# Attention value outputs handled two chunks at a time across both halves of one PSUM bank, with paired eviction and low-part subtraction

A Trainium2 kernel in raw Bass, reviewed for correctness before it was run.

## The reference

~~~python
import jax, jax.numpy as jnp
from jax import lax
import numpy as np
D_MODEL = 1024
BATCH = 1
SEQ = 256
DEPTH = 2
CHUNK = 64
HEAD_DIM = 64
N_Q_HEADS = D_MODEL // HEAD_DIM
GQA_GROUP = 8
N_KV_HEADS = N_Q_HEADS // GQA_GROUP
WINDOW = 128
WIN_CHUNKS = WINDOW // CHUNK
ROPE_THETA = 10000.0
CONV_CHANNELS = D_MODEL
CONV_WIDTH = 31
D_FF = 2816
FFN_CONV_WIDTH = 3
EPS = 1e-5
NEG_INF = -1e30
ATTN_W = N_Q_HEADS * HEAD_DIM
KV_W = N_KV_HEADS * HEAD_DIM
IN_PROJ = ATTN_W + 2 * KV_W + 2 * CONV_CHANNELS + 2 * D_MODEL
SPLITS = (ATTN_W, ATTN_W + KV_W, ATTN_W + 2 * KV_W, ATTN_W + 2 * KV_W + 2 * CONV_CHANNELS)
kernel_name = 'hybrid_swa_sink_conformer_conv_convffn'
def rmsnorm(x, g):
    xf = x.astype(jnp.float32)
    y = xf * lax.rsqrt(jnp.mean(xf * xf, axis=-1, keepdims=True) + EPS)
    return (y * g.astype(jnp.float32)).astype(x.dtype)
def layernorm(x, g, b):
    xf = x.astype(jnp.float32)
    mu = jnp.mean(xf, axis=-1, keepdims=True)
    xc = xf - mu
    y = xc * lax.rsqrt(jnp.mean(xc * xc, axis=-1, keepdims=True) + EPS)
    return (y * g.astype(jnp.float32) + b.astype(jnp.float32)).astype(x.dtype)
def rope_tables(positions):
    inv_freq = ROPE_THETA ** (-jnp.arange(0, HEAD_DIM, 2, dtype=jnp.float32) / HEAD_DIM)
    ang = positions.astype(jnp.float32)[..., None] * inv_freq
    return jnp.cos(ang), jnp.sin(ang)
def apply_rope(t, cos, sin):
    tf = t.astype(jnp.float32)
    t1, t2 = jnp.split(tf, 2, axis=-1)
    c = cos[:, :, None, :]
    s = sin[:, :, None, :]
    return jnp.concatenate([t1 * c - t2 * s, t2 * c + t1 * s], axis=-1).astype(t.dtype)
def causal_dwconv(x, w, b):
    k = w.shape[0]
    y = lax.conv_general_dilated(
        x, w[:, None, :].astype(x.dtype), window_strides=(1,), padding=[(k - 1, 0)],
        dimension_numbers=('NWC', 'WIO', 'NWC'), feature_group_count=x.shape[-1])
    return y + b
def _shift_chunks(t, o):
    if o == 0:
        return t
    pad = jnp.zeros_like(t[:, :o])
    return jnp.concatenate([pad, t[:, :-o]], axis=1)
def sliding_window_sink_attention(q, k, v, sinks):
    B, S = q.shape[0], q.shape[1]
    n_chunks = S // CHUNK
    offsets = list(range(WIN_CHUNKS - 1, -1, -1))
    qc = q.reshape(B, n_chunks, CHUNK, N_KV_HEADS, GQA_GROUP, HEAD_DIM)
    kc = k.reshape(B, n_chunks, CHUNK, N_KV_HEADS, HEAD_DIM)
    vc = v.reshape(B, n_chunks, CHUNK, N_KV_HEADS, HEAD_DIM)
    kb = jnp.concatenate([_shift_chunks(kc, o) for o in offsets], axis=2)
    vb = jnp.concatenate([_shift_chunks(vc, o) for o in offsets], axis=2)
    scale = HEAD_DIM ** -0.5
    s = jnp.einsum('bcqkgd,bcjkd->bckgqj', qc, kb).astype(jnp.float32) * scale
    key_chunk_off = jnp.repeat(jnp.array(offsets, dtype=jnp.int32), CHUNK)
    valid = (jnp.arange(n_chunks, dtype=jnp.int32)[:, None] - key_chunk_off[None, :]) >= 0
    s = jnp.where(valid[None, :, None, None, None, :], s, NEG_INF)
    sink = sinks.astype(jnp.float32).reshape(N_KV_HEADS, GQA_GROUP)[None, None, :, :, None, None]
    m = jnp.maximum(jnp.max(s, axis=-1, keepdims=True), sink)
    p = jnp.exp(s - m)
    denom = jnp.sum(p, axis=-1, keepdims=True) + jnp.exp(sink - m)
    probs = (p / denom).astype(v.dtype)
    o = jnp.einsum('bckgqj,bcjkd->bcqkgd', probs, vb)
    return o.reshape(B, S, ATTN_W)
def setup_inputs(seed: int = 0) -> dict:
    key = jax.random.key(seed)
    ks = jax.random.split(key, 20)
    f32 = jnp.float32
    def nrm(k, shape, scale):
        return jax.random.normal(k, shape, f32) * scale
    x = jax.random.normal(ks[0], (BATCH, SEQ, D_MODEL), f32)
    stream_offset = jax.random.randint(ks[1], (BATCH,), 0, 64, dtype=jnp.int32) * CHUNK
    positions = stream_offset[:, None] + jnp.arange(SEQ, dtype=jnp.int32)[None, :]
    return {
        'x': x,
        'positions': positions,
        'attn_norm_g': 1.0 + nrm(ks[2], (DEPTH, D_MODEL), 0.02),
        'w_in': nrm(ks[3], (DEPTH, D_MODEL, IN_PROJ), D_MODEL ** -0.5),
        'attn_sinks': nrm(ks[4], (DEPTH, N_Q_HEADS), 0.5),
        'w_attn_o': nrm(ks[5], (DEPTH, ATTN_W, D_MODEL), ATTN_W ** -0.5),
        'conv_dw_w': nrm(ks[6], (DEPTH, CONV_WIDTH, CONV_CHANNELS), CONV_WIDTH ** -0.5),
        'conv_dw_b': nrm(ks[7], (DEPTH, CONV_CHANNELS), 0.02),
        'conv_ln_g': 1.0 + nrm(ks[8], (DEPTH, CONV_CHANNELS), 0.02),
        'conv_ln_b': nrm(ks[9], (DEPTH, CONV_CHANNELS), 0.02),
        'w_conv_o': nrm(ks[10], (DEPTH, CONV_CHANNELS, D_MODEL), CONV_CHANNELS ** -0.5),
        'w_out': nrm(ks[11], (DEPTH, D_MODEL, D_MODEL), D_MODEL ** -0.5),
        'ffn_norm_g': 1.0 + nrm(ks[12], (DEPTH, D_MODEL), 0.02),
        'w_ffn_up': nrm(ks[13], (DEPTH, D_MODEL, 2 * D_FF), D_MODEL ** -0.5),
        'ffn_dw_w': nrm(ks[14], (DEPTH, FFN_CONV_WIDTH, 2 * D_FF), FFN_CONV_WIDTH ** -0.5),
        'ffn_dw_b': nrm(ks[15], (DEPTH, 2 * D_FF), 0.02),
        'w_ffn_down': nrm(ks[16], (DEPTH, D_FF, D_MODEL), D_FF ** -0.5),
        'final_norm_g': 1.0 + nrm(ks[17], (D_MODEL,), 0.02),
    }
def reference(x, positions, attn_norm_g, w_in, attn_sinks, w_attn_o, conv_dw_w, conv_dw_b,
              conv_ln_g, conv_ln_b, w_conv_o, w_out, ffn_norm_g, w_ffn_up, ffn_dw_w,
              ffn_dw_b, w_ffn_down, final_norm_g):
    B, S = x.shape[0], x.shape[1]
    cos, sin = rope_tables(positions)
    for l in range(DEPTH):
        h = rmsnorm(x, attn_norm_g[l])
        proj = h @ w_in[l]
        q, k, v, conv_in, gate_logits = jnp.split(proj, SPLITS, axis=-1)
        q = apply_rope(q.reshape(B, S, N_Q_HEADS, HEAD_DIM), cos, sin)
        k = apply_rope(k.reshape(B, S, N_KV_HEADS, HEAD_DIM), cos, sin)
        v = v.reshape(B, S, N_KV_HEADS, HEAD_DIM)
        y_attn = sliding_window_sink_attention(q, k, v, attn_sinks[l]) @ w_attn_o[l]
        ca, cb = jnp.split(conv_in, 2, axis=-1)
        u = ca * jax.nn.sigmoid(cb)
        u = causal_dwconv(u, conv_dw_w[l], conv_dw_b[l])
        u = jax.nn.silu(layernorm(u, conv_ln_g[l], conv_ln_b[l]))
        y_conv = u @ w_conv_o[l]
        g_attn, g_conv = jnp.split(gate_logits, 2, axis=-1)
        merged = jax.nn.sigmoid(g_attn) * y_attn + jax.nn.sigmoid(g_conv) * y_conv
        x = x + merged @ w_out[l]
        h = rmsnorm(x, ffn_norm_g[l])
        up = causal_dwconv(h @ w_ffn_up[l], ffn_dw_w[l], ffn_dw_b[l])
        gt, val = jnp.split(up, 2, axis=-1)
        x = x + (jax.nn.silu(gt) * val) @ w_ffn_down[l]
    return rmsnorm(x, final_norm_g)
_drawn_inputs = setup_inputs
def setup_inputs(seed=0):
    import zlib
    import numpy as np
    out = dict(_drawn_inputs(seed))
    spreads = {}
    factors = {'attn_norm_g': 4.548,
     'attn_sinks': 8.0,
     'conv_dw_b': 2.673,
     'conv_ln_g': 4.945,
     'conv_ln_b': 5.633,
     'ffn_norm_g': 2.891,
     'ffn_dw_b': 2.8,
     'final_norm_g': 2.871}
    for name, (base, spread) in spreads.items():
        noise = np.random.default_rng([zlib.crc32(name.encode()), seed]).standard_normal(out[name].shape)
        drawn = base * np.exp(spread * noise) if base else spread * noise
        out[name] = __import__('jax').numpy.asarray(drawn.astype(out[name].dtype))
    for name, factor in factors.items():
        out[name] = (out[name] * factor).astype(out[name].dtype)
    return out
~~~

## The kernel before

This version passed the check below.

Parts that the change does not touch are left out, as marked.

~~~python
import concourse.bass as bass
from concourse import mybir
from contextlib import ExitStack
DEPTH, D_MODEL, SEQ = 2, 1024, 256
CHUNK, HEAD_DIM, N_HEADS, N_KV = 64, 64, 16, 2
CONV_WIDTH, D_FF = 31, 2816
THETA, EPS = 10000.0, 1e-5
P = 128
NT = D_MODEL // P
T = SEQ
FT = D_FF // P
N_CHUNKS = SEQ // CHUNK
N_PAIRS = N_HEADS // 2
GROUPS = N_CHUNKS * N_KV
GROUP_PAIRS = N_PAIRS // N_KV
BLOCKS = 16
UNIT = BLOCKS * P
RING = 3
U_GLU, U_KV, U_Q, U_GATE = 0, 8, 9, 13
U_AO, U_CO, U_OUT, U_FFN = 21, 25, 29, 33
FFN_STEPS = FT // 2
UNITS = U_FFN + 3 * FFN_STEPS
PIECES = 4
PIECE = UNIT // PIECES
UNSCALED = RING
PIECE_LOADS = ((0, 1, 2, 2), (0, 0, 2, 2), (0, 0, 0, 0))
WARMUPS = 13
QUARTER = P // 4
USES = UNITS // RING
DOWN_BANKS, DOWN_PAIRS = (2, 0, 1, 2, 0, 1, 2, 1), (0, 0, 0, 1, 1, 2, 2, 3)
WIDE = 3
PA_G, PA_CB, PA_LG, PA_LB, PA_FG = 0, 8, 16, 24, 32
PA_CW = 40
PA_SINK = PA_CW + NT * CONV_WIDTH
PA_FW = PA_SINK + N_PAIRS
NPAR = PA_FW + 2 * FT * 4
C_FREQ, C_EPS, C_HALFPI, C_GAIN, C_ID = 0, 1, 2, 4, 20
NCONST, NEARLY = 148, 20
TAPS = CONV_WIDTH
CONV_PAIRS, POOL_TILE, LAST_TILE = ((0, 1), (3, 4), (5, 6)), 2, 7
FIRST_TAPS = (TAPS + 1) // 2
CONV_STEPS = TAPS * len(CONV_PAIRS) + FIRST_TAPS
CONV_BOUNDS = ((37, 42, 47, 51, 51), (39, 45, 51, 55, 59))
CONV_DONE = (2 * TAPS, 4 * TAPS, 6 * TAPS, 2 * CONV_STEPS)
PRODUCT_BUFFERS = 3
PRODUCT_UNITS = (7, 8, 9, 10, 11, 12, 14, 16, 17, 18, 19, 20, 21, 22)
PRODUCTS = (TAPS + 1) // 2
ADDITIONS = PRODUCTS - 1
assert len(PRODUCT_UNITS) == PRODUCTS - 2
ROUNDING = 1.5 * 2.0 ** 23
PI_BELOW = 3.1415925
ANGLE_SCALES = (2 ** 20, 2 ** 10, 1)
TABLE_STEPS = 3 + 5 * len(ANGLE_SCALES)
# ... lines 54 to 61 left out
def hybrid_encoder(nc, x_in, pos_in, const_in, par_in, gf_in, w_in, y_out):
    f32, f32r, i32 = mybir.dt.float32, mybir.dt.float32r, mybir.dt.int32
    ALU, ACT, AX = mybir.AluOpType, mybir.ActivationFunctionType, mybir.AxisListType
    ctx = ExitStack()
    with ctx:
        def sb(name, shape, dt=f32):
            return ctx.enter_context(nc.sbuf_tensor(name, shape, dt))
        def pb(name):
            return ctx.enter_context(nc.psum_tensor(name, [P, 2, T], f32))
        def sem(name):
            return ctx.enter_context(nc.semaphore(name))
# ... lines 73 to 99 left out
        vwin = sb("vwin", [P, N_CHUNKS, P])
        probs = [sb(f"probs{i}", [P, GROUP_PAIRS, P]) for i in range(2)]
        probsT = [sb(f"probsT{i}", [P, GROUP_PAIRS, P]) for i in range(2)]
        top = sb("top", [P, GROUPS, GROUP_PAIRS, 2])
        less_top = sb("less_top", [P, GROUPS, GROUP_PAIRS, 2])
        mass = sb("mass", [P, GROUPS, GROUP_PAIRS, 2])
        whole, rstd = sb("whole", [P, GROUPS, GROUP_PAIRS]), sb("rstd", [P, T])
        rope_a = gate[:, 1, 4:6, :]
        f_both = [both[:, n, :, :] for both in (o_both, h_both) for n in range(NT)]
        f_more = sb("f_more", [P, 4, 2, T], f32r)
        f_both += [both[:, n, :, :] for both, n in [(f_more, n) for n in range(4)] + [(u_both, 6), (u_both, 7)]]
        f_rows = [tile.rearrange("p a t -> p (a t)") for tile in f_both]
        pos_i, turns = probs[0][:, 0:2, :].bitcast(i32), probsT[0][:, 2:4, :]
        ang, aabs = gate[:, 0, 0, :], gate[:, 0, 1, :]
        mean_parts = kvraw[:, 0, :]
        four = ctx.enter_context(nc.psum_tensor("four", [P, 4, 2, T], f32))
        pu = [four[:, s, :, :] for s in range(RING)]
        ps = [pb(f"ps{i}") for i in range(2)]
        pt, po, pc = pb("pt"), four[:, 3, :, :], pb("pc")
        banks = [four[:, 2:4, :, :], four[:, 0:2, :, :]]
        sums, lows = [pair[:, :, 0, :] for pair in banks], [pair[:, :, 1, :] for pair in banks]
        low_copies = [kr, kvraw]
        co_out = [sums[i % 2] if i < WIDE else four[:, 0, :, :] for i in range(4)]
        down = [ps[0], ps[1], pt, pc]
        four_rows = [four[:, n, :, :].rearrange("p a t -> p (a t)") for n in range(4)]
        down_rows = [four_rows[n] for n in (2, 0, 3, 1)]
        up, parts = [ps[0], ps[1]], [pt, pc]
        x_rows = gate[:, 0, :, :].rearrange("p n t -> p (n t)").rearrange("p (a c) -> p a c", a=2)
        gains = gate[:, 1, 0:4, :].rearrange("p (b n) t -> p b (n t)", b=2)
        square_rows = [tile[:, :, :].rearrange("p a t -> p (a t)") for tile in (kvraw, kr, vwin, probs[0])]
        row_sums, row_parts = sb("row_sums", [P, 4]), sb("row_parts", [P, 2])
        row_logs, row_roots = sb("row_logs", [P, 2]), sb("row_roots", [P, 2])
        angles = ps[0][:, 0, :]
        swish = [pt, pc]
        fold = [h32[:, n, :] for n in range(2)]
        outputs = po[:, 0, :].rearrange("p (b t) -> p b t", b=GROUP_PAIRS)
        raw_in = [sem(f"raw_in{s}") for s in range(RING)]
        piece_in = [[sem(f"piece_in{s}_{p}") for p in range(PIECES)] for s in range(RING)]
        hi_ready = [sem(f"hi_ready{s}") for s in range(RING)]
        lo_ready = [sem(f"lo_ready{s}") for s in range(RING)]
        unit_done = [sem(f"unit_done{s}") for s in range(RING)]
        x_in_s = [sem(f"x_in{p}") for p in range(NT // 2)]
        c_in, matrices_in, pos_s, gf_in_s = sem("const_in"), sem("matrices_in"), sem("pos_in"), sem("gf_in")
        par_in_s = [sem(f"par_in{l}") for l in range(DEPTH)]
        x_copied, folded = sem("x_copied"), sem("folded")
        squares_added = sem("squares_added")
        copied, x_kept, glu_scaled, abs_ready = sem("copied"), sem("x_kept"), sem("glu_scaled"), sem("abs_ready")
        first_added, half_low = sem("first_added"), sem("half_low")
        setup, table, act_table = sem("setup"), sem("table"), sem("act_table")
        par_ready, pad_zero = sem("par_ready"), sem("pad_zero")
        quarters_done, quarters_kept = sem("quarters_done"), sem("quarters_kept")
        up_low, up_sum = sem("up_low"), sem("up_sum")
        x_moved, rows_turned, rows_added = sem("x_moved"), sem("rows_turned"), sem("rows_added")
        row_sum, row_part, row_log, row_root = sem("row_sum"), sem("row_part"), sem("row_log"), sem("row_root")
# ... lines 154 to 160 left out
        s_done, mx_step, exp_done, den_step, p_ready = sem("s_done"), sem("mx_step"), sem("exp_done"), sem("den_step"), sem("p_ready")
        tr_done, pt_ready, pv_done, oh_ready, ol_ready = sem("tr_done"), sem("pt_ready"), sem("pv_done"), sem("oh_ready"), sem("ol_ready")
        xc_ready, t_ready, silu_ready, uh_ready, ul_ready = sem("xc_ready"), sem("t_ready"), sem("silu_ready"), sem("uh_ready"), sem("ul_ready")
        gate_ready, m_step = sem("gate_ready"), sem("m_step")
# ... lines 165 to 195 left out
        def _(sp):
            def load_unit(s, at):
                sp.dma_start(raw[s][:, :], w_in[at, :, :].rearrange("a p n -> p (a n)")).then_inc(raw_in[s], 16)
            def load_pieces(s, first, last):
                at = slice(first * PIECE, last * PIECE)
                sp.dma_start(raw[s][:, at], w_in[s:s + 1, :, at].rearrange("a p n -> p (a n)")).then_inc(piece_in[s][first], 16)
            def load_x(first, last):
                at = slice(2 * first, 2 * last)
                sp.dma_start(x[:, at, :], x_in[:, at, :]).then_inc(x_in_s[first], 16)
            load_x(0, 1)
            load_pieces(0, 0, 1)
# ... lines 207 to 228 left out
        def _(pool):
# ... lines 230 to 232 left out
            def split_low(s, n):
                pool.wait_ge(hi_ready[s], hi_count(n))
                nc.gpsimd.tensor_tensor(wlo[s][:, :], raw[s][:, :], whi[s][:, :].bitcast(f32), ALU.subtract).then_inc(lo_ready[s], 1)
            def split_low_in_halves():
                pool.wait_ge(hi_ready[0], hi_count(1))
                for at, ready in ((slice(0, UNIT // 2), half_low), (slice(UNIT // 2, UNIT), lo_ready[0])):
                    nc.gpsimd.tensor_tensor(wlo[0][:, at], raw[0][:, at], whi[0][:, at].bitcast(f32), ALU.subtract).then_inc(ready, 1)
            def add_products(l, n):
                pool.wait_ge(tap_products, l * PRODUCTS + n + 2)
# ... lines 242 to 251 left out
            for s in range(RING):
                for p in range(PIECES):
                    at = slice(p * PIECE, (p + 1) * PIECE)
                    pool.wait_ge(hi_ready[s], p + 1)
                    nc.gpsimd.tensor_tensor(wlo[s][:, at], raw[s][:, at], whi[s][:, at].bitcast(f32), ALU.subtract).then_inc(lo_ready[s], 1)
            for l in range(DEPTH):
                for r in range(1, U_FFN // RING):
# ... lines 259 to 274 left out
        def _(act):
            A = nc.scalar.activation
            act.dma_start(const[:, 0:NEARLY], const_in[:, 0:NEARLY]).then_inc(c_in, 16)
            def split_high(l, s, n):
                act.wait_ge(raw_in[s], (l * USES + n) * 16)
                act.wait_ge(unit_done[s], l * USES + n)
                A(whi[s][:, :], raw[s][:, :], ACT.Copy).then_inc(hi_ready[s], 1)
            def next_high(l, u):
                if u + RING < UNITS:
# ... lines 284 to 307 left out
            def high_piece(s, p):
                at = slice(p * PIECE, (p + 1) * PIECE)
                act.wait_ge(piece_in[s][PIECE_LOADS[s][p]], 16)
                A(whi[s][:, at], raw[s][:, at], ACT.Copy).then_inc(hi_ready[s], 1)
            def load_roots():
                act.preload_act_table_set("natural_log_exp_and_others")
# ... lines 314 to 318 left out
            def keep_quarters(bank, n):
                act.wait_ge(quarters_done, n)
                A(mean_parts, bank, ACT.Copy).then_inc(quarters_kept, 1)
            def gained_high(l, p, src):
                for t in (2 * p, 2 * p + 1):
                    gain = const[:, C_GAIN + l * NT + t:C_GAIN + l * NT + t + 1]
                    last = A(uh[:, t, :], src[:, t % 2, :], ACT.Copy, scale=gain)
                last.then_inc(uh_ready, 1)
            def high_pair(high, ready, before, p, src):
                act.wait_ge(h32_ready, before + 2 * p + 2)
                A(high[:, 2 * p:2 * p + 2, :], src, ACT.Copy).then_inc(ready, 1)
            def square(p):
                A(po[:, :, :] if p == 0 else sq[:, 2 * p:2 * p + 2, :], x[:, 2 * p:2 * p + 2, :], ACT.Square).then_inc(sq_ready, 1)
            load_roots()
            act.wait_ge(c_in, 16)
# ... lines 334 to 356 left out
            for l in range(DEPTH):
                par = par_all[:, l * NPAR:(l + 1) * NPAR]
                for i in range(NT):
# ... lines 360 to 367 left out
                    if i == 1:
# ... lines 369 to 373 left out
                        taps = par[:, PA_CW:PA_CW + NT * CONV_WIDTH]
                        A(taps, taps, ACT.Copy, scale=0.5).then_inc(par_ready, 1)
                    if i > 1:
                        next_high(l, u)
                    if i == 3 and l == 0:
                        act.dma_start(par_all[:, NPAR:2 * NPAR], par_in[:, NPAR:2 * NPAR]).then_inc(par_in_s[1], 16)
                    if i == 2:
                        for pairs in (top, less_top):
                            for g in range(N_KV):
# ... lines 383 to 386 left out
                                A(swapped[0:64], both[64:128], ACT.Copy)
                                A(swapped[64:128], both[0:64], ACT.Copy).then_inc(par_ready, 1)
                def swap_halves(n, src, tiles, scale):
                    if n:
# ... lines 391 to 404 left out
                if l == 0:
                    next_high(l, u)
                swap_halves(0, pu[u % RING][:, 0:1, :], 1, HEAD_DIM ** -0.5)
                A(kvraw[:, 1, :], pu[u % RING][:, 1, :], ACT.Copy).then_inc(kv_raw, 1)
                if l > 0:
                    next_high(l, u)
                for i in range(4):
                    u = U_Q + i
                    act.wait_ge(unit_done[u % RING], finished(l, u))
                    if l == 0:
                        next_high(l, u)
                    swap_halves(1 + i, pu[u % RING][:, :, :], 2, 1.0)
                    if i == 1:
                        act.wait_ge(vt_done, l + 1)
                        A(vwin[0:CHUNK, 0, :], po[0:CHUNK, 0, 0:P], ACT.Copy).then_inc(v_ready, 1)
                        A(vwin[:, 1:N_CHUNKS, :], po[:, :, :].rearrange("p a (b t) -> p (a b) t", t=P)[:, 1:N_CHUNKS, :], ACT.Copy).then_inc(v_ready, 1)
                    if l > 0:
                        next_high(l, u)
                def evict_transposed(n):
                    act.wait_ge(tr_done, l * GROUPS + n + 1)
                    A(probsT[n % 2][:, :, :], pt[:, :, :].rearrange("p a (b t) -> p (a b) t", t=P), ACT.Copy).then_inc(pt_ready, 1)
                def high_of_o(n):
                    c, g = n % N_CHUNKS, n // N_CHUNKS
                    act.wait_ge(pv_done, l * GROUPS + n + 1)
                    A(oh[:, 4 * g:4 * g + 4, CHUNK * c:CHUNK * c + CHUNK], outputs, ACT.Copy).then_inc(oh_ready, 1)
                def exps(n):
                    keys = CHUNK if n % N_CHUNKS == 0 else P
                    g = n // N_CHUNKS
                    act.wait_ge(mx_step, (l * GROUPS + n) * 3 + 3)
                    scores = ps[n % 2][:, :, :].rearrange("p a (b t) -> p (a b) t", t=P)
                    A(mass[:, n, :, 0], mass[:, n, :, 0], ACT.Exp)
                    for j in range(GROUP_PAIRS):
                        last = A(probs[n % 2][:, j, 0:keys], scores[:, j, 0:keys], ACT.Exp,
                                 bias=less_top[:, n, j, 0:1], accum_out=mass[:, n, j, 1:2])
                    last.then_inc(exp_done, 1)
                def probabilities(n):
                    keys = CHUNK if n % N_CHUNKS == 0 else P
                    act.wait_ge(den_step, (l * GROUPS + n) * 2 + 2)
                    for j in range(GROUP_PAIRS):
                        pr = probs[n % 2][:, j, 0:keys]
                        last = A(pr, pr, ACT.Copy, scale=whole[:, n, j:j + 1])
                    last.then_inc(p_ready, 1)
                for i in range(NT):
                    u = U_GATE + i
                    if i >= 1:
                        evict_transposed(i - 1)
                    if l > 0 or i > 1:
                        exps(i)
                    elif i == 0:
                        exps(0)
                        exps(1)
                    if i >= 2:
                        high_of_o(i - 2)
                    probabilities(i)
                    if i == 4:
                        act.wait_ge(rope_done, l * 10 + 10)
                    act.wait_ge(unit_done[u % RING], finished(l, u))
                    A(gate[:, :, i, :], pu[u % RING][:, :, :], ACT.Tanh, scale=0.5).then_inc(gate_ready, 1)
                    next_high(l, u)
                evict_transposed(GROUPS - 1)
                high_of_o(GROUPS - 2)
                high_of_o(GROUPS - 1)
                keep_quarters(ps[0][:, 1, :], l * 1 + 1)
                next_high(l, U_AO)
                for p in range(NT // 2):
                    act.wait_ge(xc_ready, l * 4 + p + 1)
                    A(pc[:, :, :] if p == 0 else sq[:, 2 * p:2 * p + 2, :], cv[:, 2 * p:2 * p + 2, :], ACT.Square).then_inc(sq_ready, 1)
                next_high(l, U_AO + 1)
                load_roots()
                inverse_root(ps[1][:, 0, :], l * 4 + 3, l * 3 + 2, ps[1][:, 1, :])
                for p in range(NT // 2):
# ... lines 476 to 485 left out
                def keep_low(i, u):
                    act.wait_ge(unit_done[u % RING], finished(l, u))
                    A(low_copies[i % 2][:, :, :], lows[i % 2], ACT.Copy).then_inc(up_low, 1)
                for i in range(4):
                    if i < WIDE:
                        keep_low(i, U_CO + i)
                    act.wait_ge(m_step, l * 12 + 4 + 2 * i + 2)
                    A(hh[:, 2 * i:2 * i + 2, :], co_out[i], ACT.Copy, scale=0.5).then_inc(hh_ready, 1)
                    next_high(l, U_CO + i)
                if l == DEPTH - 1:
# ... lines 496 to 516 left out
                def hidden_high(i):
                    act.wait_ge(f_ready, k0 + i + 1)
                    A(f_both[i][:, 0, :], parts[i % 2][:, 1, :], ACT.Copy).then_inc(fh_ready, 1)
                for i in range(FT):
                    keep_low(i, U_FFN + i)
# ... lines 522 to 530 left out
                def next_input(p):
                    act.wait_ge(x_ready, l * 8 + 4 + p + 1)
                    A(po[:, :, :] if p == 0 else sq[:, 2 * p:2 * p + 2, :], down[p][:, :, :], ACT.Square).then_inc(sq_ready, 1)
                    gained_high(l + 1, p, down[p][:, :, :])
                def move_quarters(i):
# ... lines 536 to 573 left out
            act.wait_ge(y_gained, 1)
            A(y_rows[:, 3, :], down_rows[3], ACT.Copy, scale=row_roots[:, 1:2]).then_inc(y_last, 1)
            act.wait_ge(y_last, 1)
            act.dma_start(y_out[:, 3, :], y_rows[:, 3, :]).then_inc(y_out_s, 16)
        @block.vector
        def _(dve):
            V = nc.vector
            V.memset(vwin[CHUNK:P, 0, :], 0.0).then_inc(setup, 1)
            done = [0]
            def step(instruction):
# ... lines 584 to 599 left out
            def normalise(l):
                dve.wait_ge(rstd_ready, l * 3 + 1)
                def low(p):
                    dve.wait_ge(hh_ready, l * 8 + p + 1)
                    V.tensor_tensor(hl[:, 2 * p:2 * p + 2, :], down[p][:, :, :],
                                    hh[:, 2 * p:2 * p + 2, :].bitcast(f32), ALU.subtract).then_inc(hl_ready, 1)
                scale_glu(l, 0)
                scale_glu(l, 1)
# ... lines 608 to 628 left out
            def add_squares_of(l, p):
                dve.wait_ge(sq_ready, l * 12 + p + 1)
                if p > 1:
                    dve.wait_ge(first_added, l * 5 + 1)
                V.tensor_tensor(po[:, :, :], sq[:, 2 * p:2 * p + 2, :], po[:, :, :], ALU.add).then_inc(first_added, 1)
            def fold_first_squares(l):
                dve.wait_ge(sq_ready, l * 12 + 4)
                dve.wait_ge(first_added, l * 5 + 2)
                V.tensor_tensor(fold[0], sq[:, 7, :], po[:, 1, :], ALU.add).then_inc(first_added, 1)
                V.tensor_tensor(po[:, 0, :], sq[:, 6, :], po[:, 0, :], ALU.add).then_inc(first_added, 1)
                dve.wait_ge(first_added, l * 5 + 4)
                V.tensor_tensor(fold[1], fold[0], po[:, 0, :], ALU.add).then_inc(first_added, 1)
            dve.wait_ge(c_in, 16)
            for p in range(NT // 2):
# ... lines 643 to 655 left out
            for l in range(DEPTH):
# ... lines 657 to 715 left out
                def maxima(n):
                    keys = CHUNK if n % N_CHUNKS == 0 else P
                    scores = ps[n % 2][:, :, :].rearrange("p a (b t) -> p (a b) t", t=P)[:, :, 0:keys]
                    first = (l * GROUPS + n) * 3
# ... lines 720 to 726 left out
                dve.wait_ge(kv_raw, l + 1)
                rotate(0, pu[U_KV % RING][:, 0:1, :], 1, HEAD_DIM ** -0.5, [(slice(64 * g, 64 * g + 64), kr[64 * odd:64 * odd + 64, g:g + 1, :]) for g in range(N_KV) for odd in range(2)])
                conv(bounds[0], bounds[1])
                for i in range(4):
                    rotate(1 + i, pu[(U_Q + i) % RING][:, :, :], 2, 1.0, [(slice(0, P), qr[:, 2 * i:2 * i + 2, :])])
                    if i < 3:
                        conv(bounds[i + 1], bounds[i + 2])
                    if l == 0 and i == 2:
                        dve.wait_ge(par_ready, 5)
                        maxima(0)
                        maxima(1)
                def denominators(n):
                    keys = CHUNK if n % N_CHUNKS == 0 else P
                    first = (l * GROUPS + n) * 2
                    dve.wait_ge(exp_done, l * GROUPS + n + 1)
                    V.tensor_reduce(whole[:, n, :], mass[:, n, :, :], AX.X, ALU.add).then_inc(den_step, 1)
                    dve.wait_ge(den_step, first + 1)
                    if keys < P:
                        V.memset(probs[n % 2][:, :, keys:P], 0.0)
                    V.reciprocal(whole[:, n, :], whole[:, n, :]).then_inc(den_step, 1)
                def low_of_o(n):
                    c, g = n % N_CHUNKS, n // N_CHUNKS
                    dve.wait_ge(oh_ready, l * GROUPS + n + 1)
                    at = (slice(0, P), slice(4 * g, 4 * g + 4), slice(CHUNK * c, CHUNK * c + CHUNK))
                    V.tensor_tensor(ol[at], outputs, oh[at].bitcast(f32), ALU.subtract).then_inc(ol_ready, 1)
                dve.wait_ge(par_ready, l * 5 + 5)
                step_now = bounds[-1]
                if l == 0:
                    conv(step_now, step_now + 1)
                    denominators(0)
                    conv(step_now + 1, step_now + 6)
                    denominators(1)
                    conv(step_now + 6, step_now + 17)
                    step_now += 17
                for i in range(2 if l == 0 else 0, GROUPS):
                    taps = (4, 3) if i < CONV_STEPS - bounds[-1] - 6 * GROUPS else (3, 3)
                    if l == 0:
                        taps = (4, 3) if i < GROUPS - 1 else (3, 3)
                    maxima(i)
                    conv(step_now, step_now + taps[0])
                    denominators(i)
                    if i >= 2:
                        low_of_o(i - 2)
                    conv(step_now + taps[0], step_now + sum(taps))
                    step_now += sum(taps)
                low_of_o(GROUPS - 2)
                low_of_o(GROUPS - 1)
                def merge_attention(i):
                    u = U_AO + i
                    dve.wait_ge(gate_ready, l * NT + NT)
                    dve.wait_ge(unit_done[u % RING], finished(l, u))
                    g0 = gate[:, 0, 2 * i:2 * i + 2, :]
                    V.scalar_tensor_tensor(g0, g0, 1.0, pu[u % RING][:, :, :], ALU.add, ALU.mult).then_inc(m_step, 1)
                assert step_now == CONV_STEPS
                dve.wait_ge(stat_done, l * 4 + 2)
                for p in range(NT // 2):
                    c2 = cv[:, 2 * p:2 * p + 2, :]
                    V.tensor_tensor(c2, c2, ps[0][:, 0, :].unsqueeze(1).to_broadcast([P, 2, T]), ALU.subtract).then_inc(xc_ready, 1)
                for p in (1, 2):
                    dve.wait_ge(sq_ready, l * 12 + 4 + p + 1)
                    if p > 1:
# ... lines 788 to 802 left out
                for p in range(NT // 2):
# ... lines 804 to 806 left out
                    V.tensor_tensor(ul[:, 2 * p:2 * p + 2, :], swish[p % 2][:, :, :], uh[:, 2 * p:2 * p + 2, :].bitcast(f32),
                                    ALU.subtract).then_inc(ul_ready, 1)
                    if p == 1:
                        merge_attention(2)
                merge_attention(3)
                dve.wait_ge(ul_ready, l * 12 + 8)
                for i in range(4):
# ... lines 814 to 825 left out
                    V.scalar_tensor_tensor(hl[:, 2 * i:2 * i + 2, :], y, 0.5, hh[:, 2 * i:2 * i + 2, :].bitcast(f32),
                                           ALU.mult, ALU.subtract).then_inc(hl_ready, 1)
                def input_low(i):
                    y = co_out[i]
# ... lines 830 to 889 left out
                def hidden_low(i):
                    dve.wait_ge(fh_ready, k0 + i + 1)
                    V.tensor_tensor(f_both[i][:, 1, :], parts[i % 2][:, 1, :], f_both[i][:, 0, :].bitcast(f32),
                                    ALU.subtract).then_inc(fl_ready, 1)
                for i in range(FT):
                    scale_up(i)
# ... lines 896 to 947 left out
        def _(pe):
            MM = nc.tensor.matmul
# ... lines 950 to 1016 left out
            for l in range(DEPTH):
# ... lines 1018 to 1021 left out
                def in_pairs(u, hi, lo, ready):
# ... lines 1023 to 1026 left out
                    paired_unit(s, hi, lo, ready, {})
                def parts_ready(high, high_before, low, low_before):
                    def ready(p):
                        pe.wait_ge(high, high_before + p + 1)
                        pe.wait_ge(low, low_before + p + 1)
                    return ready
                def scores(n):
                    g = n // N_CHUNKS
                    pe.wait_ge(rope_done, l * 10 + (6 if g == 0 else 10))
                    if n:
                        pe.wait_ge(exp_done, l * GROUPS + n)
                    for j in range(GROUP_PAIRS):
                        for m in (n, n + 1):
                            c = m % N_CHUNKS
                            keys, queries = slice(max(c - 1, 0) * CHUNK, (c + 1) * CHUNK), slice(CHUNK * c, CHUNK * c + CHUNK)
                            bank = ps[m % 2][:, :, :].rearrange("p a (b t) -> p (a b) t", t=P)
                            for odd in range(2):
                                rows, to = slice(64 * odd, 64 * odd + 64), slice(64 * (odd ^ (m % 2)), 64 * (odd ^ (m % 2)) + 64)
                                last = MM(bank[to, j, 0:keys.stop - keys.start], qr[rows, GROUP_PAIRS * g + j, queries],
                                          kr[rows, g, keys], start=True, stop=True)
                    last.then_inc(s_done, 2)
                def transpose_probs(n):
                    pe.wait_ge(p_ready, l * GROUPS + n + 1)
                    pe.wait_ge(rope_done, l * 10 + 10)
                    if n:
                        pe.wait_ge(pt_ready, l * GROUPS + n)
                    bank = pt[:, :, :].rearrange("p a (b t) -> p (a b) t", t=P)
                    for j in range(GROUP_PAIRS):
                        last = nc.tensor.transpose(bank[:, j, :], probs[n % 2][:, j, :], ident)
                    last.then_inc(tr_done, 1)
                def values(n):
                    c, g = n % N_CHUNKS, n // N_CHUNKS
                    pe.wait_ge(v_ready, l * 2 + 2)
                    pe.wait_ge(pt_ready, l * GROUPS + n + 1)
                    if n:
                        pe.wait_ge(ol_ready, l * GROUPS + n)
                    for odd in range(2):
                        rows, queries = slice(64 * odd, 64 * odd + 64), slice(CHUNK * (odd ^ (n % 2)), CHUNK * (odd ^ (n % 2)) + CHUNK)
                        last = MM(outputs[rows, :, :], vwin[:, c, HEAD_DIM * g:HEAD_DIM * g + HEAD_DIM],
                                  probsT[n % 2][:, :, queries], start=True, stop=True)
                    last.then_inc(pv_done, 1)
                def convolved(p):
                    return conv_step, l * 2 * CONV_STEPS + CONV_DONE[p]
                def squared(n):
                    return sq_ready, l * 12 + n
                h_ready = parts_ready(hh_ready, l * 8, hl_ready, l * 8)
                def unscaled_parts(p):
                    pe.wait_ge(uh_ready, l * 12 + p + 1)
                    pe.wait_ge(ul_ready, l * 12 + p + 1)
                def first_total():
                    pe.wait_ge(first_added, l * 5 + 5)
                    MM(po[:, 0, :], ones[:, :], fold[1], start=True, stop=True, skip_group_check=True).then_inc(stat_done, 1)
                if l == 0:
                    unit_by_parts(U_GLU, uh, ul, uh_ready, ul_ready)
                    unit_by_parts(U_GLU + 1, uh, ul, uh_ready, ul_ready, first_total)
                    pe.wait_ge(table, 7)
                    unit_by_parts(U_GLU + 2, uh, ul, uh_ready, ul_ready)
                else:
                    pe.wait_ge(x_ready, (l - 1) * 8 + 7)
# ... lines 1086 to 1108 left out
                windows = po[:, :, :].rearrange("p a (b t) -> p (a b) t", t=P)
                for c in range(1, N_CHUNKS):
                    nc.tensor.transpose(windows[:, c, :], kvraw[:, 1, CHUNK * (c - 1):CHUNK * (c + 1)], ident)
                nc.tensor.transpose(windows[0:CHUNK, 0, :], kvraw[:, 1, 0:CHUNK], ident).then_inc(vt_done, 1)
                for i in range(4):
                    if i < 3:
# ... lines 1115 to 1118 left out
                def group_half(i, group):
                    s, n = (U_AO + i) % RING, uses(l, U_AO + i)
                    if group == 0:
                        pe.wait_ge(*result_read(l, U_AO + i - RING))
                        pe.wait_ge(hi_ready[s], hi_count(n))
                        pe.wait_ge(lo_ready[s], lo_count(s, n))
                        pe.wait_ge(oh_ready, l * GROUPS + N_CHUNKS)
                        pe.wait_ge(ol_ready, l * GROUPS + N_CHUNKS)
                    else:
                        pe.wait_ge(oh_ready, l * GROUPS + GROUPS)
                        pe.wait_ge(ol_ready, l * GROUPS + GROUPS)
                    for m in range(2):
                        for k in range(GROUP_PAIRS * group, GROUP_PAIRS * (group + 1)):
                            last = product(pu[s][:, m, :], s, 2 * k + m, oh[:, k, :], ol[:, k, :],
                                           k == 0 and m == 0, k == NT - 1, True)
                    if group == 1:
                        last.then_inc(unit_done[s], 1)
                for i in range(GROUPS):
                    if i + 1 < GROUPS:
                        standard(U_GATE + i + 1, hh, hl, None, {(1, 0): lambda: scores(i + 1)} if i % 2 else {})
                    else:
                        group_half(0, 0)
                    if i == GROUPS - 1:
                        values(i - 1)
                    transpose_probs(i)
                    if 0 < i < GROUPS - 1:
                        values(i - 1)
                group_half(1, 0)
                values(GROUPS - 1)
                pe.wait_ge(exp_done, l * GROUPS + GROUPS - 1)
                pe.wait_ge(pool_conv, l + 1)
                sum_quarters(ps[0][:, 1, :], cv, range(0, 4), False, *convolved(1))
                sum_quarters(ps[0][:, 1, :], cv, range(4, 8), True, *convolved(3))
                group_half(0, 1)
                add_quarters(ps[0][:, 0, :], l * 1 + 1, True, True)
                group_half(1, 1)
                def sum_variance():
                    pe.wait_ge(squares_added, l * 5 + 5)
                    MM(ps[1][:, 0, :], ones[:, :], fold[1], start=True, stop=True, skip_group_check=True).then_inc(stat_done, 1)
                standard(U_AO + 2, oh, ol, None, {
                    (1, 2): sum_variance})
                standard(U_AO + 3, oh, ol)
                u_parts = parts_ready(uh_ready, l * 12 + 4, ul_ready, l * 12 + 4)
                merged = parts_ready(hh_ready, l * 8 + 4, hl_ready, l * 8 + 4)
                scaled = parts_ready(uh_ready, l * 12 + 8, ul_ready, l * 12 + 8)
                def high_products(u, to, both, ks, m):
                    for k in ks:
                        w = slice((2 * k + m) * P, (2 * k + m + 1) * P)
                        MM(to[:, m, :, :].rearrange("p a t -> p (a t)"), whi[u % RING][:, w], both[:, k, :, :].rearrange("p a t -> p (a t)"),
                           start=(k == 0), stop=False, skip_group_check=True)
                def low_products(u, to, both, ks, m):
                    for k in ks:
                        w = slice((2 * k + m) * P, (2 * k + m + 1) * P)
                        last = MM(to[:, m, 1, :], wlo[u % RING][:, w], both[:, k, 0, :], start=False, stop=(k == NT - 1), skip_group_check=True)
                    return last
                def wide_unit(u, to, both):
                    pe.wait_ge(hi_ready[u % RING], hi_count(uses(l, u)))
                    for m in range(2):
                        high_products(u, to, both, range(NT), m)
                        if m == 0:
                            pe.wait_ge(lo_ready[u % RING], lo_count(u % RING, uses(l, u)))
                        last = low_products(u, to, both, range(NT), m)
                    last.then_inc(unit_done[u % RING], 1)
                def wide_in_pairs(u, to, both, ready):
                    pe.wait_ge(hi_ready[u % RING], hi_count(uses(l, u)))
                    pe.wait_ge(lo_ready[u % RING], lo_count(u % RING, uses(l, u)))
# ... lines 1185 to 1209 left out
                pe.wait_ge(folded, l * 5 + 5)
                MM(ps[0][:, 0, :], ones[:, :], fold[1], start=True, stop=True, skip_group_check=True).then_inc(stat_done, 1)
                pe.wait_ge(x_copied, l * 4 + 4)
                wide_unit(U_FFN + 1, banks[1], u_both)
# ... lines 1214 to 1280 left out
def kernel(**inputs):
# ... lines 1282 to 1339 left out
    args = [nc.dram_tensor("in_" + n, v.shape, mybir.dt.from_np(v.dtype), kind="ExternalInput").ap() for n, v in arrays.items()]
    out = nc.dram_tensor("out_y", (P, 2 * SEQ // P, D_MODEL // 2), mybir.dt.float32, kind="ExternalOutput").ap()
# ... lines 1342 to 1346 left out
~~~

## The change

The attention output of each chunk-and-group step used only half of the `po` bank, and each step needed its own ScalarE copy to `oh` and VectorE subtraction into `ol`. The change lets even steps write the first half of the bank and odd steps the second. The first six steps then leave in three paired copies and three paired subtractions, which removes instructions and cross-engine waits. The last two steps keep the single form, so that the tail of the phase still overlaps with the output projection.

~~~diff
--- before.py
+++ after.py
@@ -131,9 +131,10 @@
         row_logs, row_roots = sb("row_logs", [P, 2]), sb("row_roots", [P, 2])
         angles = ps[0][:, 0, :]
         swish = [pt, pc]
         fold = [h32[:, n, :] for n in range(2)]
-        outputs = po[:, 0, :].rearrange("p (b t) -> p b t", b=GROUP_PAIRS)
+        outputs = [po[:, a, :].rearrange("p (b t) -> p b t", b=GROUP_PAIRS) for a in range(2)]
+        output_pair = po[:, :, :].rearrange("p a (b t) -> p a b t", b=GROUP_PAIRS)
         raw_in = [sem(f"raw_in{s}") for s in range(RING)]
         piece_in = [[sem(f"piece_in{s}_{p}") for p in range(PIECES)] for s in range(RING)]
         hi_ready = [sem(f"hi_ready{s}") for s in range(RING)]
         lo_ready = [sem(f"lo_ready{s}") for s in range(RING)]
@@ -425,9 +426,14 @@
                     A(probsT[n % 2][:, :, :], pt[:, :, :].rearrange("p a (b t) -> p (a b) t", t=P), ACT.Copy).then_inc(pt_ready, 1)
                 def high_of_o(n):
                     c, g = n % N_CHUNKS, n // N_CHUNKS
                     act.wait_ge(pv_done, l * GROUPS + n + 1)
-                    A(oh[:, 4 * g:4 * g + 4, CHUNK * c:CHUNK * c + CHUNK], outputs, ACT.Copy).then_inc(oh_ready, 1)
+                    A(oh[:, 4 * g:4 * g + 4, CHUNK * c:CHUNK * c + CHUNK], outputs[n % 2], ACT.Copy).then_inc(oh_ready, 1)
+                def high_of_both(n):
+                    c, g = n % N_CHUNKS, n // N_CHUNKS
+                    act.wait_ge(pv_done, l * GROUPS + n + 2)
+                    both = oh[:, 4 * g:4 * g + 4, CHUNK * c:CHUNK * c + 2 * CHUNK].rearrange("p b (a t) -> p a b t", a=2)
+                    A(both, output_pair, ACT.Copy).then_inc(oh_ready, 2)
                 def exps(n):
                     keys = CHUNK if n % N_CHUNKS == 0 else P
                     g = n // N_CHUNKS
                     act.wait_ge(mx_step, (l * GROUPS + n) * 3 + 3)
@@ -452,10 +458,10 @@
                         exps(i)
                     elif i == 0:
                         exps(0)
                         exps(1)
-                    if i >= 2:
-                        high_of_o(i - 2)
+                    if i % 2 and i >= 3:
+                        high_of_both(i - 3)
                     probabilities(i)
                     if i == 4:
                         act.wait_ge(rope_done, l * 10 + 10)
                     act.wait_ge(unit_done[u % RING], finished(l, u))
@@ -747,9 +753,15 @@
                 def low_of_o(n):
                     c, g = n % N_CHUNKS, n // N_CHUNKS
                     dve.wait_ge(oh_ready, l * GROUPS + n + 1)
                     at = (slice(0, P), slice(4 * g, 4 * g + 4), slice(CHUNK * c, CHUNK * c + CHUNK))
-                    V.tensor_tensor(ol[at], outputs, oh[at].bitcast(f32), ALU.subtract).then_inc(ol_ready, 1)
+                    V.tensor_tensor(ol[at], outputs[n % 2], oh[at].bitcast(f32), ALU.subtract).then_inc(ol_ready, 1)
+                def low_of_both(n):
+                    c, g = n % N_CHUNKS, n // N_CHUNKS
+                    dve.wait_ge(oh_ready, l * GROUPS + n + 2)
+                    at = (slice(0, P), slice(4 * g, 4 * g + 4), slice(CHUNK * c, CHUNK * c + 2 * CHUNK))
+                    high, low = [half[at].rearrange("p b (a t) -> p a b t", a=2) for half in (oh, ol)]
+                    V.tensor_tensor(low, output_pair, high.bitcast(f32), ALU.subtract).then_inc(ol_ready, 2)
                 dve.wait_ge(par_ready, l * 5 + 5)
                 step_now = bounds[-1]
                 if l == 0:
                     conv(step_now, step_now + 1)
@@ -764,10 +776,10 @@
                         taps = (4, 3) if i < GROUPS - 1 else (3, 3)
                     maxima(i)
                     conv(step_now, step_now + taps[0])
                     denominators(i)
-                    if i >= 2:
-                        low_of_o(i - 2)
+                    if i % 2 and i >= 3:
+                        low_of_both(i - 3)
                     conv(step_now + taps[0], step_now + sum(taps))
                     step_now += sum(taps)
                 low_of_o(GROUPS - 2)
                 low_of_o(GROUPS - 1)
@@ -1057,15 +1069,18 @@
                 def values(n):
                     c, g = n % N_CHUNKS, n // N_CHUNKS
                     pe.wait_ge(v_ready, l * 2 + 2)
                     pe.wait_ge(pt_ready, l * GROUPS + n + 1)
-                    if n:
+                    if n and (n % 2 == 0 or n == GROUPS - 1):
                         pe.wait_ge(ol_ready, l * GROUPS + n)
                     for odd in range(2):
                         rows, queries = slice(64 * odd, 64 * odd + 64), slice(CHUNK * (odd ^ (n % 2)), CHUNK * (odd ^ (n % 2)) + CHUNK)
-                        last = MM(outputs[rows, :, :], vwin[:, c, HEAD_DIM * g:HEAD_DIM * g + HEAD_DIM],
+                        last = MM(outputs[n % 2][rows, :, :], vwin[:, c, HEAD_DIM * g:HEAD_DIM * g + HEAD_DIM],
                                   probsT[n % 2][:, :, queries], start=True, stop=True)
-                    last.then_inc(pv_done, 1)
+                    if n >= GROUPS - 2:
+                        last.then_inc(pv_done, 1)
+                    elif n % 2:
+                        last.then_inc(pv_done, 2)
                 def convolved(p):
                     return conv_step, l * 2 * CONV_STEPS + CONV_DONE[p]
                 def squared(n):
                     return sq_ready, l * 12 + n
@@ -1139,11 +1154,12 @@
                     else:
                         group_half(0, 0)
                     if i == GROUPS - 1:
                         values(i - 1)
+                    elif i and i % 2 == 0:
+                        values(i - 2)
+                        values(i - 1)
                     transpose_probs(i)
-                    if 0 < i < GROUPS - 1:
-                        values(i - 1)
                 group_half(1, 0)
                 values(GROUPS - 1)
                 pe.wait_ge(exp_done, l * GROUPS + GROUPS - 1)
                 pe.wait_ge(pool_conv, l + 1)
~~~

## The check

The check is the build for the chip, then a run in the instruction-level simulator with its race detector on. The run must end, and the outputs must be finite and agree with the reference within bounds. The ways it can end:

A. it passes
B. a data race: two accesses to the same memory (SBUF, PSUM or DRAM) that nothing orders, a PSUM bank conflict among them
C. a semaphore race: a wait that different increments can meet, or an increment or clear that is not ordered with a wait and can change what the wait sees
D. deadlock or hang: instructions wait on each other for ever, whether the build finds the cycle, the simulator stops, or the run times out
E. NaN or inf turns up in an output or on the way
F. wrong values: finite, but they differ from the reference by more than the check allows
G. a read of memory that was never written or still holds another tile's data, or an access out of bounds
H. the build refuses the kernel: no space, an operand or instruction that the hardware rules do not allow, or a check of the builder such as low-precision accumulation
I. the chip stops the program with an error

## The review, before the run

**PSUM bank `po`.** `po` is `four[:, 3, :, :]`, 512 fp32 per partition, so `outputs[0]` and `outputs[1]` are the two halves of one bank.
- Before the first write, `pe.wait_ge(v_ready, l * 2 + 2)` covers both `vwin` copies, which read both halves.
- Even `n` waits `ol_ready >= l*8+n`. The values 2, 4 and 6 are exactly what `low_of_both(0)`, `(2)` and `(4)` produce with +2 each. Each of those waited for the matching ScalarE copy.
- Odd `n` of 1, 3, 5 has no wait of its own. It follows the even step's wait on the same engine, and no reader starts until the odd step raises `pv_done`.
- `values(7)` shares the bank with the single reads of step 6. It waits `ol_ready >= 7`, which is `low_of_o(6)`. No engine can read the bank while PE writes it.
- Every matmul here is `start=True, stop=True`. The PSUM page says `first_mm` clears bits and not data, so step 1 does not harm step 0's half. `scores` already packs a bank this way.
- After the phase, `group_half(·, 1)` waits `ol_ready >= l*8+8` before later units reuse the bank.

**Counts per layer.**
- `pv_done` runs 2, 4, 6, 7, 8. The waits are `n + 2` = 2, 4, 6 in `high_of_both`, then 7 and 8 in `high_of_o`.
- `oh_ready` and `ol_ready` run 2, 4, 6, 7, 8. `group_half` waits for 4 and 8, and both are reached.
- All totals remain 8, so the `l * GROUPS` bases hold in layer 1. An increment of 2 already exists in `last.then_inc(s_done, 2)`.

**`probsT`, the place that deserves the least trust.** Formerly ScalarE had waited on `pv_done` for step n before `evict_transposed(n + 2)` overwrote the buffer. Now `evict_transposed(2)` at ScalarE trip 3 comes before `high_of_both(0)`. Its only order is `tr_done >= 3`.
- On PE, trip 2 issues `values(0)`, `values(1)`, then `transpose_probs(2)`, so that increment follows both reads.
- Trips 4 and 6 repeat this for steps 2, 3 and 4, 5. `evict_transposed(7)` follows `transpose_probs(7)`, long after `values(5)`.
- PE matmuls complete in program order. The kernel already relies on this wherever only `last` increments.
- The old order, with values after the transpose, would have raced here. The move in front of `transpose_probs(i)` is what makes it safe.

**Deadlock.**
- PE trip 2 needs `pt_ready` 2, from `evict_transposed(1)` at ScalarE trip 2, whose transpose is at PE trip 1.
- PE trip 4 needs `ol_ready` 2, from VectorE trip 3 after ScalarE trip 3, which needs `pv_done` 2 from PE trip 2. It also needs `pt_ready` 4, from the start of ScalarE trip 4.
- PE trip 6 needs `ol_ready` 4 from trip 5.
- PE trip 7 needs 4 for `group_half(0, 0)`. `values(6)` then needs 6, from VectorE trip 7 behind `high_of_both(4)`, whose `pv_done` 6 comes from PE trip 6.
- `values(7)` needs `evict_transposed(7)` and `low_of_o(6)`; neither depends on it.
- VectorE computes `denominators(i)` before `low_of_both`, so ScalarE's `probabilities(i)` is not blocked. No cycle exists, and layer 1 differs only in starting trips 0 and 1 inside the loops.

**Shapes and layout.** `output_pair` is `[P, 2, 4, 64]` with a = parity. The pairs start at n = 0, 2, 4, hence c = 0, 2, 0, so a pair never crosses a KV group. `"p b (a t) -> p a b t"` sends a=0 to chunk c and a=1 to chunk c+1, matching `outputs[n % 2]`. Copy and subtraction use the same view, and all 128 rows and 256 columns of each half are written.

**Instruction rules.** The operands have three free dimensions. The VectorE operand page gives `s3s3d3_tt` three 3-D patterns; partitions are counted separately. That fits `tensor_tensor`. The ScalarE copy needs three as well; the visible code has no earlier example, a small residual risk. Only one input is in PSUM.

**Numerics.** The products, rounding to the high part and subtraction are the same per element.

**Hidden parts.** Another user of `po[:, 1, :]` during attention would break this. None is visible: the statistics right after attention use `ps[0]` and `ps[1]`, and the ring uses `four[:, 0:3]`.

Chances: A 91%, B 4%, C 0.5%, D 1%, E 0.5%, F 1%, G 0.5%, H 1.3%, I 0.2%.

Forecast: A

## The result

The version passed the check. It also gave the right result on a Trainium2 chip.

## An earlier try

An earlier version of this change failed with a data race:

~~~text
PsumBankConflict: PSUM bank conflict (core 0): DVE READ(four) and the earlier Activation READ(four) both use PSUM bank 3, partitions 0-31, and nothing orders them: the earlier instruction is Activation instruction #157 and engine DVE is only synchronized with Activation instructions through #156. Two engines may not access one 2048-byte PSUM bank within the same 32-partition quadrant at the same time, reads included and whether or not their bytes overlap (here partitions 0-127 on Activation and 0-127 on DVE): the bank is one single-ported RAM per partition and the hardware does not arbitrate. On trn2 the NEFF runs to completion and NRT reports TRAINIUM_NC_ERROR_TYPE_PSUM_COLLISION (NRT_EXEC_COMPLETED_WITH_ERR, code 1004), a colliding read can return corrupted data and a colliding Activation or DVE write is mostly dropped; measured for every pairing of a PE write, an Activation read or write and a DVE read or write in one block, clean across quadrants and across banks. Order the two with a semaphore wait, or put them on different banks. (neuron-cc's scheduler fences such pairs, in a pass concourse does not run; Tile serializes the accesses to each PSUM bank.)
[cut]
~~~

From that version to this one:

~~~diff
--- before.py
+++ after.py
@@ -127,18 +127,19 @@
         x_rows = gate[:, 0, :, :].rearrange("p n t -> p (n t)").rearrange("p (a c) -> p a c", a=2)
         gains = gate[:, 1, 0:4, :].rearrange("p (b n) t -> p b (n t)", b=2)
         square_rows = [tile[:, :, :].rearrange("p a t -> p (a t)") for tile in (kvraw, kr, vwin, probs[0])]
         row_sums, row_parts = sb("row_sums", [P, 4]), sb("row_parts", [P, 2])
         row_logs, row_roots = sb("row_logs", [P, 2]), sb("row_roots", [P, 2])
         angles = ps[0][:, 0, :]
         swish = [pt, pc]
         fold = [h32[:, n, :] for n in range(2)]
         outputs = [po[:, a, :].rearrange("p (b t) -> p b t", b=GROUP_PAIRS) for a in range(2)]
+        output_pair = po[:, :, :].rearrange("p a (b t) -> p a b t", b=GROUP_PAIRS)
         raw_in = [sem(f"raw_in{s}") for s in range(RING)]
         piece_in = [[sem(f"piece_in{s}_{p}") for p in range(PIECES)] for s in range(RING)]
         hi_ready = [sem(f"hi_ready{s}") for s in range(RING)]
         lo_ready = [sem(f"lo_ready{s}") for s in range(RING)]
         unit_done = [sem(f"unit_done{s}") for s in range(RING)]
         x_in_s = [sem(f"x_in{p}") for p in range(NT // 2)]
         c_in, matrices_in, pos_s, gf_in_s = sem("const_in"), sem("matrices_in"), sem("pos_in"), sem("gf_in")
         par_in_s = [sem(f"par_in{l}") for l in range(DEPTH)]
         x_copied, folded = sem("x_copied"), sem("folded")
@@ -421,18 +422,23 @@
                     if l > 0:
                         next_high(l, u)
                 def evict_transposed(n):
                     act.wait_ge(tr_done, l * GROUPS + n + 1)
                     A(probsT[n % 2][:, :, :], pt[:, :, :].rearrange("p a (b t) -> p (a b) t", t=P), ACT.Copy).then_inc(pt_ready, 1)
                 def high_of_o(n):
                     c, g = n % N_CHUNKS, n // N_CHUNKS
                     act.wait_ge(pv_done, l * GROUPS + n + 1)
                     A(oh[:, 4 * g:4 * g + 4, CHUNK * c:CHUNK * c + CHUNK], outputs[n % 2], ACT.Copy).then_inc(oh_ready, 1)
+                def high_of_both(n):
+                    c, g = n % N_CHUNKS, n // N_CHUNKS
+                    act.wait_ge(pv_done, l * GROUPS + n + 2)
+                    both = oh[:, 4 * g:4 * g + 4, CHUNK * c:CHUNK * c + 2 * CHUNK].rearrange("p b (a t) -> p a b t", a=2)
+                    A(both, output_pair, ACT.Copy).then_inc(oh_ready, 2)
                 def exps(n):
                     keys = CHUNK if n % N_CHUNKS == 0 else P
                     g = n // N_CHUNKS
                     act.wait_ge(mx_step, (l * GROUPS + n) * 3 + 3)
                     scores = ps[n % 2][:, :, :].rearrange("p a (b t) -> p (a b) t", t=P)
                     A(mass[:, n, :, 0], mass[:, n, :, 0], ACT.Exp)
                     for j in range(GROUP_PAIRS):
                         last = A(probs[n % 2][:, j, 0:keys], scores[:, j, 0:keys], ACT.Exp,
                                  bias=less_top[:, n, j, 0:1], accum_out=mass[:, n, j, 1:2])
@@ -448,20 +454,19 @@
                     u = U_GATE + i
                     if i >= 1:
                         evict_transposed(i - 1)
                     if l > 0 or i > 1:
                         exps(i)
                     elif i == 0:
                         exps(0)
                         exps(1)
                     if i % 2 and i >= 3:
-                        high_of_o(i - 3)
-                        high_of_o(i - 2)
+                        high_of_both(i - 3)
                     probabilities(i)
                     if i == 4:
                         act.wait_ge(rope_done, l * 10 + 10)
                     act.wait_ge(unit_done[u % RING], finished(l, u))
                     A(gate[:, :, i, :], pu[u % RING][:, :, :], ACT.Tanh, scale=0.5).then_inc(gate_ready, 1)
                     next_high(l, u)
                 evict_transposed(GROUPS - 1)
                 high_of_o(GROUPS - 2)
                 high_of_o(GROUPS - 1)
@@ -744,37 +749,42 @@
                     dve.wait_ge(den_step, first + 1)
                     if keys < P:
                         V.memset(probs[n % 2][:, :, keys:P], 0.0)
                     V.reciprocal(whole[:, n, :], whole[:, n, :]).then_inc(den_step, 1)
                 def low_of_o(n):
                     c, g = n % N_CHUNKS, n // N_CHUNKS
                     dve.wait_ge(oh_ready, l * GROUPS + n + 1)
                     at = (slice(0, P), slice(4 * g, 4 * g + 4), slice(CHUNK * c, CHUNK * c + CHUNK))
                     V.tensor_tensor(ol[at], outputs[n % 2], oh[at].bitcast(f32), ALU.subtract).then_inc(ol_ready, 1)
+                def low_of_both(n):
+                    c, g = n % N_CHUNKS, n // N_CHUNKS
+                    dve.wait_ge(oh_ready, l * GROUPS + n + 2)
+                    at = (slice(0, P), slice(4 * g, 4 * g + 4), slice(CHUNK * c, CHUNK * c + 2 * CHUNK))
+                    high, low = [half[at].rearrange("p b (a t) -> p a b t", a=2) for half in (oh, ol)]
+                    V.tensor_tensor(low, output_pair, high.bitcast(f32), ALU.subtract).then_inc(ol_ready, 2)
                 dve.wait_ge(par_ready, l * 5 + 5)
                 step_now = bounds[-1]
                 if l == 0:
                     conv(step_now, step_now + 1)
                     denominators(0)
                     conv(step_now + 1, step_now + 6)
                     denominators(1)
                     conv(step_now + 6, step_now + 17)
                     step_now += 17
                 for i in range(2 if l == 0 else 0, GROUPS):
                     taps = (4, 3) if i < CONV_STEPS - bounds[-1] - 6 * GROUPS else (3, 3)
                     if l == 0:
                         taps = (4, 3) if i < GROUPS - 1 else (3, 3)
                     maxima(i)
                     conv(step_now, step_now + taps[0])
                     denominators(i)
                     if i % 2 and i >= 3:
-                        low_of_o(i - 3)
-                        low_of_o(i - 2)
+                        low_of_both(i - 3)
                     conv(step_now + taps[0], step_now + sum(taps))
                     step_now += sum(taps)
                 low_of_o(GROUPS - 2)
                 low_of_o(GROUPS - 1)
                 def merge_attention(i):
                     u = U_AO + i
                     dve.wait_ge(gate_ready, l * NT + NT)
                     dve.wait_ge(unit_done[u % RING], finished(l, u))
                     g0 = gate[:, 0, 2 * i:2 * i + 2, :]
~~~

## Why

The main hazard is `po`. It is `four[:, 3, :, :]`, one PSUM bank, so `outputs[0]` and `outputs[1]` use different columns of a single bank. The PSUM page says two engines must not use one bank in the same quadrant at once, and this covers two reads of different columns.

**Two readers of the bank.** The earlier try decides this point. Its PE code was the same. Its ScalarE made two copies, `high_of_o(i - 3)` and `high_of_o(i - 2)`, and its VectorE made two subtractions.

- The first subtraction waited only for `oh_ready` at `n + 1`, which is the first copy. Nothing ordered it with the second copy, which read the other half.
- The tool named this kind of pair: a "DVE READ(four)" against an "Activation READ(four)" on bank 3, with DVE synchronized "only" through the Activation instruction before.
- The present version has one copy, which raises `oh_ready` by 2, and one subtraction behind `dve.wait_ge(oh_ready, l * GROUPS + n + 2)`. No second copy is left to overlap.

In the other direction, the next ScalarE copy must not meet an earlier subtraction. `high_of_both(2)` needs `pv_done` 4 from `values(3)`. That follows `values(2)` on PE, which waits for `ol_ready` 2, raised by `low_of_both(0)`. The same chain holds for step 4, and from step 4 to step 6.

**The tail.** Steps 6 and 7 keep single reads, so this pair has the earlier try's shape: `high_of_o(7)` and `low_of_o(6)` read different halves. Here PE orders them. `if n and (n % 2 == 0 or n == GROUPS - 1):` makes `values(7)` wait for `ol_ready` 7, which is `low_of_o(6)`, and `high_of_o(7)` waits for `pv_done` 8 from `values(7)`. Without the clause `n == GROUPS - 1`, PE could write the bank while step 6 is still being read (not run).

**PE writes against readers.** Even steps from 2 on wait for all earlier subtractions of the layer, at counts 2, 4 and 6. Steps 1, 3 and 5 need no `ol_ready` wait. Each follows its even step on PE, and `pv_done` rises by 2 only at the odd step. Had each step raised it by 1, a copy that waited only for `n + 1` could have started while the odd step wrote (not run); `high_of_both` waits for `n + 2`.

**`probsT`.** `evict_transposed(n + 2)` overwrites the buffer that `values(n)` reads.

- Before the change, ScalarE had already waited for `pv_done` of step n.
- Now `evict_transposed(2)` in ScalarE trip 3 comes ahead of `high_of_both(0)`, so only `tr_done` is left as order.
- It suffices because `values(i - 2)` and `values(i - 1)` now stand before `transpose_probs(i)` at even `i`. The TensorE page states that matmuls complete in program order.
- With `transpose_probs(i)` left first, `tr_done` would say nothing about the value matmuls, and ScalarE could overwrite their operand (not run).

**Counts and progress.** Per layer, `pv_done`, `oh_ready` and `ol_ready` each pass through 2, 4, 6, 7, 8. Every printed wait on them names one of these values, and the total of 8 keeps the base `l * GROUPS` true in layer 1. PE trip 4 needs `ol_ready` 2 from VectorE trip 3. That needs ScalarE trip 3 and then PE trip 2, so the chain runs backward in trips and closes no cycle.

**Layout and values.** Pairs start at c = 0 or c = 2 and stay within one KV group. `high` and `low` use the same rearranged view as the copy. Each value matmul has `start=True, stop=True`, so clearing the bank's bits does not harm the finished half.

The evidence does not settle whether the change saves time. It also does not fix which loop trip held instruction #157 in the earlier try; the pairing given above comes from the code.

## On a chip

The PSUM page says that colliding reads on the chip can return wrong data, near the edge of the overlap even without an error, so ordering is better proved from the waits than from one clean run. This version did give the right result on a Trainium2 chip. Nothing shown tells how its speed compares with the version before.

## The review in hindsight

The forecast was right. The deciding steps were the counts 2, 4, 6, 7, 8 set against every wait, and the finding that `probsT` had lost its `pv_done` order for even steps and regained one by the move in front of `transpose_probs(i)`.

One gap is real. The argument for the bank concluded "No engine can read the bank while PE writes it", which covers PE against a reader only. Two readers on one bank also conflict, and that is where the earlier try failed.

The review's facts were enough to close the point: "Each of those waited for the matching ScalarE copy" gives one direction, and the `ol_ready` waits on PE give the other. It did not draw the conclusion for `high_of_o(7)` against `low_of_o(6)`. Those read different halves and are ordered by the `ol_ready` wait in `values(7)` together with the `pv_done` wait in `high_of_o(7)`.

The doubt about the ScalarE copy's three free dimensions is closed by the pass.

## What to carry to other kernels

When two results are packed into halves of one PSUM bank, list every pair of accesses to the bank from different engines, reads against reads included, and find the waits that order each pair; disjoint columns do not help. When one wide instruction replaces two, raise its increment and its consumers' waits together and follow the totals into the next layer. When a wait moves later, look for other buffers it was protecting by accident, as `pv_done` did for `probsT`.
